# A change to a kernel

A Trainium2 kernel in Tile. Each change is traced through the code before it is run; then its result is given, and at the end why.

## The inputs

From the reference program:

~~~python
D_MODEL = 1024
BATCH = 1
SEQ = 1024
DEPTH = 2
N_MIXERS = 2
D_TOK = 3 * D_MODEL // 4
D_MEM = D_MODEL - D_TOK
HG_EXPAND = 128
HG_HEADS = D_TOK // HG_EXPAND
HG_VDIM = D_TOK // HG_HEADS
HG_CHUNK = 64
GM_CHUNK = 128
GM_GROUPS = 6
GM_GDIM = D_TOK // GM_GROUPS
MEM_LEN = 256
MEM_HEADS = 4
MEM_HDIM = D_MEM // MEM_HEADS
D_FF = -(-8 * D_MODEL // (3 * 256)) * 256
N_A = (DEPTH + 1) // 2
N_B = DEPTH // 2
EPS = 1e-6
kernel_name = "hybrid_hgrn2_gmlp_memxattn"
_first_inputs = setup_inputs
_narrow_inputs = setup_inputs
_drawn_inputs = setup_inputs
def setup_inputs(seed: int = 0) -> dict:
    key = jax.random.key(seed)
    ks = jax.random.split(key, 20)
    f32 = jnp.float32
    def nrm(k, shape, s):
        return jax.random.normal(k, shape, f32) * s
    return {
        "x": nrm(ks[0], (BATCH, SEQ, D_MODEL), 1.0),
        "mem": nrm(ks[1], (BATCH, MEM_LEN, D_MODEL), 1.0),
        "mix_norm": 1.0 + nrm(ks[2], (DEPTH, D_MODEL), 0.02),
        "mem_norm": 1.0 + nrm(ks[3], (DEPTH, D_MODEL), 0.02),
        "w_mem_kv": nrm(ks[4], (DEPTH, D_MODEL, 2 * D_MEM), D_MODEL ** -0.5),
        "w_out": nrm(ks[5], (DEPTH, D_TOK + D_MEM, D_MODEL), (D_TOK + D_MEM) ** -0.5),
        "hg_w_in": nrm(ks[6], (N_A, D_MODEL, 4 * D_TOK + D_MEM), D_MODEL ** -0.5),
        "hg_lb": nrm(ks[7], (DEPTH + 1, D_TOK), 0.5),
        "hg_onorm": 1.0 + nrm(ks[8], (N_A, D_TOK), 0.02),
        "gm_w_in": nrm(ks[9], (N_B, D_MODEL, 2 * D_TOK + D_MEM), D_MODEL ** -0.5),
        "gm_ln_g": 1.0 + nrm(ks[10], (N_B, D_TOK), 0.02),
        "gm_ln_b": nrm(ks[11], (N_B, D_TOK), 0.02),
        "gm_ws": nrm(ks[12], (N_B, GM_GROUPS, GM_CHUNK, GM_CHUNK), GM_CHUNK ** -0.5),
        "gm_bs": 1.0 + nrm(ks[13], (N_B, GM_GROUPS, GM_CHUNK), 0.02),
        "ffn_norm": 1.0 + nrm(ks[14], (DEPTH, D_MODEL), 0.02),
        "w_ffn_in": nrm(ks[15], (DEPTH, D_MODEL, 2 * D_FF), D_MODEL ** -0.5),
        "w_ffn_out": nrm(ks[16], (DEPTH, D_FF, D_MODEL), D_FF ** -0.5),
        "final_norm": 1.0 + nrm(ks[17], (D_MODEL,), 0.02),
    }
def setup_inputs(seed=0):
    import zlib
    import numpy as np
    out = dict(_first_inputs(seed))
    spreads = {}
    factors = {'mem_norm': 8.0,
     'hg_onorm': 5.107,
     'gm_ln_g': 8.0,
     'gm_ln_b': 8.0,
     'gm_bs': 6.528,
     'ffn_norm': 2.962,
     'final_norm': 2.87}
    for name, (base, spread) in spreads.items():
        noise = np.random.default_rng([zlib.crc32(name.encode()), seed]).standard_normal(out[name].shape)
        drawn = base * np.exp(spread * noise) if base else spread * noise
        out[name] = __import__('jax').numpy.asarray(drawn.astype(out[name].dtype))
    for name, factor in factors.items():
        out[name] = (out[name] * factor).astype(out[name].dtype)
    return out
def setup_inputs(seed=0):
    out = dict(_narrow_inputs(seed))
    wider = {'gm_ln_g': 8.31, 'gm_ln_b': 8.3, 'gm_bs': 6.9, 'final_norm': 3.23}
    for name, times in wider.items():
        mean = out[name].mean()
        out[name] = (mean + times * (out[name] - mean)).astype(out[name].dtype)
    return out
def setup_inputs(seed=0):
    import zlib
    import numpy as np
    out = dict(_drawn_inputs(seed))
    spreads = {}
    factors = {}
    for name, (base, spread) in spreads.items():
        noise = np.random.default_rng([zlib.crc32(name.encode()), seed]).standard_normal(out[name].shape)
        drawn = base * np.exp(spread * noise) if base else spread * noise
        out[name] = __import__('jax').numpy.asarray(drawn.astype(out[name].dtype))
    for name, factor in factors.items():
        out[name] = (out[name] * factor).astype(out[name].dtype)
    return out
~~~

## The kernel

This version passes the check below.

~~~python
from contextlib import ExitStack
import numpy as np
import concourse.bass as bass
import concourse.tile as tile
from concourse import mybir
from concourse._compat import with_exitstack
F32 = mybir.dt.float32
F32R = mybir.dt.float32r
U8 = mybir.dt.uint8
AF = mybir.ActivationFunctionType
ALU = mybir.AluOpType
AX = mybir.AxisListType
P = 128
D = 1024
S = 1024
HALF = 512
KB = D // P
D_TOK = 768
D_MEM = 256
HEADS = 6
M = 256
F_BLOCKS = 22
D_FF = F_BLOCKS * P
EPS = 1e-6
LEVELS = 7
MAIN_AHEAD = 2
LN_EXP_SET = 6
MEM_TAGS = [
    [("f", 4), ("q", 4)] * 4,
    [("k", 2), ("sc", 2), ("g", 2), ("pts", 2)] * 2,
]
C_MIX, C_MEMN, C_FFN, C_FIN, C_ON, C_LNG, C_LNB, C_LB = 0, 16, 32, 48, 56, 62, 68, 74
N_COLS = 92
U_KV = [0, 4]
U_V0 = 8
U_HEAD = 14
U_QM = [32, 40]
U_V1 = 34
U_U = 42
U_WO = [48, 56]
U_FI = [64, 130]
U_FO = [108, 174]
N_UNITS = 196
@with_exitstack
def trunk(ctx: ExitStack, tc: tile.TileContext, xT, memT, wu, cols, wT, bs, ident_in, out):
    nc = tc.nc
    const = ctx.enter_context(tc.tile_pool(name="const", bufs=1))
    xp = ctx.enter_context(tc.tile_pool(name="xp", bufs=16))
    hp = ctx.enter_context(tc.tile_pool(name="hp", bufs=32))
    wp = ctx.enter_context(tc.tile_pool(name="wp", bufs=1))
    nrm = ctx.enter_context(tc.tile_pool(name="nrm", bufs=2))
    ps_mm = ctx.enter_context(tc.tile_pool(name="ps_mm", bufs=4, space=bass.MemoryType.PSUM))
    ps_sm = ctx.enter_context(tc.tile_pool(name="ps_sm", bufs=4, space=bass.MemoryType.PSUM))
    dram = ctx.enter_context(tc.tile_pool(name="dram", bufs=1, space=bass.MemoryType.DRAM))
    def mm_ps():
        return ps_mm.tile([P, HALF], F32, name="mm", tag="mm")
    def sm_ps():
        return ps_sm.tile([P, HALF], F32, name="sm", tag="sm")
    cl = const.tile([P, N_COLS], F32, name="cl")
    nc.sync.dma_start(out=cl, in_=cols)
    mk = const.tile([P, LEVELS - 1, 256], U8, name="mk")
    ones_d = const.tile([P, P], F32, name="ones_d")
    nc.vector.memset(ones_d, 1.0 / D)
    ones_v = const.tile([P, P], F32, name="ones_v")
    nc.vector.memset(ones_v, 1.0 / P)
    gn = const.tile([P, C_LNG], F32, name="gn")
    nc.vector.tensor_scalar(gn, cl[:, :C_LNG], -0.5, None, op0=ALU.mult)
    def gain(c):
        return gn[:, c : c + 1]
    order = []
    order += [U_QM[0], U_QM[0] + 1, U_V0, U_V0 + 1]
    order += [U_KV[0] + i for i in range(4)] + [U_KV[1] + i for i in range(4)]
    for h in range(HEADS):
        if h in (2, 4):
            order += [U_V0 + h, U_V0 + h + 1]
        order += [U_HEAD + 3 * h, U_HEAD + 3 * h + 1]
    order += [U_HEAD + 3 * h + 2 for h in range(HEADS)]
    order += [U_WO[0] + i for i in range(8)]
    def ffn_order(layer):
        r = []
        for g in range(11):
            u = [U_FI[layer] + 2 * f + i for f in (2 * g, 2 * g + 1) for i in range(2)]
            if g == 0:
                r += u
            elif g < 10:
                r += u[:2] + [U_FO[layer] + 2 * g - 2, U_FO[layer] + 2 * g - 1] + u[2:]
            else:
                r += u + [U_FO[layer] + i for i in range(18, 22)]
        return r
    order += ffn_order(0)
    order += [U_V1 + i for i in range(6)] + [U_QM[1], U_QM[1] + 1] + [U_U + i for i in range(6)]
    order += [U_WO[1] + i for i in range(8)]
    order += ffn_order(1)
    ready = {}
    state = {"n": 0, "fetched": 0}
    raws = {}
    def fetch_unit():
        u = order[state["fetched"]]
        state["fetched"] += 1
        raws[u] = wp.tile([P, 1024], F32, name="raw", tag="raw", bufs=2)
        nc.sync.dma_start(out=raws[u], in_=wu[u])
    def load_unit():
        u = order[state["n"]]
        state["n"] += 1
        if u not in raws:
            fetch_unit()
        raw = raws.pop(u)
        wh = wp.tile([P, 1024], F32R, name="wh", tag="wh", bufs=5)
        nc.scalar.copy(wh, raw)
        wl = wp.tile([P, 1024], F32R, name="wl", tag="wl", bufs=5)
        nc.vector.tensor_tensor(wl, raw, wh.bitcast(F32), op=ALU.subtract)
        ready[u] = (wh, wl)
    def unit(u):
        while u not in ready:
            load_unit()
        for _ in range(MAIN_AHEAD):
            at = order.index(u) + MAIN_AHEAD
            if state["n"] <= at and state["n"] < len(order):
                load_unit()
        return ready[u]
    def split(src, name="h"):
        hi = hp.tile([P, HALF], F32R, name=name, tag="h")
        nc.scalar.copy(hi, src)
        lo = hp.tile([P, HALF], F32R, name=name, tag="h")
        nc.vector.tensor_tensor(lo, src, hi.bitcast(F32), op=ALU.subtract)
        return hi, lo
    def mm3(ps, a, b, first, last):
        (ah, al), (bh, bl) = a, b
        nc.tensor.matmul(ps, ah, bh, start=first, stop=False)
        nc.tensor.matmul(ps, ah, bl, start=False, stop=False)
        nc.tensor.matmul(ps, al, bh, start=False, stop=last)
    def cut(pair, sl):
        return pair[0][:, sl], pair[1][:, sl]
    def fm_unit(u, acts, kbs=range(KB), split_kb=None):
        w = unit(u)
        ps = mm_ps()
        kbs = list(kbs)
        for i, kb in enumerate(kbs):
            mm3(ps, cut(w, slice(kb * P, (kb + 1) * P)), acts[kb], i == 0, i == len(kbs) - 1)
        return ps
    def load_log_tables():
        nc.scalar.add_instruction(
            mybir.InstLoadActFuncSet(name=nc.get_next_instruction_name(), act_func_set_id=LN_EXP_SET, ins=[], outs=[])
        )
    class Sum:
        def __init__(self, adder=None, n=HALF, reload=True):
            self.acc, self.tail, self.adder, self.n, self.reload = None, None, adder or nc.gpsimd, n, reload
        def add(self, src, last=False):
            sq = nrm.tile([P, HALF], F32, name="sq", tag="sq" if self.acc is not None else "acc")[:, : self.n]
            square = nc.scalar.activation(sq, src, AF.Square)
            self.square = square if self.reload else None
            if self.acc is None:
                self.acc = sq
            elif last:
                self.tail = sq
            else:
                self.adder.tensor_tensor(self.acc, self.acc, sq, op=ALU.add)
        def rstd(self):
            ps = sm_ps()[:, : self.n]
            nc.tensor.matmul(ps, ones_d, self.acc, start=True, stop=self.tail is None)
            if self.tail is not None:
                nc.tensor.matmul(ps, ones_d, self.tail, start=False, stop=True)
            return rsqrt(ps, self.square, self.n)
    def rsqrt(ps, after, n=HALF):
        r = nrm.tile([P, HALF], F32, name="r", tag="r")[:, :n]
        a = nrm.tile([P, HALF], F32, name="a", tag="a")[:, :n]
        nc.vector.tensor_scalar(a, ps, EPS, None, op0=ALU.add)
        if after is not None:
            with tc.issue_after(after.ins):
                load_log_tables()
        nc.scalar.activation(r, a, AF.Ln)
        nc.scalar.activation(r, r, AF.Exp, scale=-0.5)
        nc.vector.tensor_tensor(a, a, r, op=ALU.mult)
        nc.vector.tensor_tensor(a, a, r, op=ALU.mult)
        nc.vector.scalar_tensor_tensor(r, a, -3.0, r, op0=ALU.add, op1=ALU.mult)
        return r
    def normed(xt, r, col):
        res = []
        for kb in range(KB):
            hf = nrm.tile([P, HALF], F32, name="hf", tag="hf")
            nc.vector.scalar_tensor_tensor(hf, xt[kb], gain(col + kb), r, op0=ALU.mult, op1=ALU.mult)
            res.append(split(hf))
        return res
    load_log_tables()
    xin = [[], []]
    def load_x(half):
        for kb in range(KB):
            t = xp.tile([P, HALF], F32, name="xin", tag="x")
            nc.sync.dma_start(out=t, in_=xT[kb, half])
            xin[half].append(t)
    load_x(0)
    fetch_unit()
    fetch_unit()
    load_x(1)
    ident = const.tile([P, P], F32, name="ident")
    nc.sync.dma_start(out=ident, in_=ident_in)
    acts = [None, None]
    def norm_in(half):
        s = Sum(nc.gpsimd if half else nc.vector, reload=False)
        for kb in range(KB):
            s.add(xin[half][kb])
        acts[half] = normed(xin[half], s.rstd(), C_MIX)
    norm_in(0)
    def together(*chains):
        chains = list(chains)
        while chains:
            chains = [c for c in chains if next(c, chains) is not chains]
    def attention(layer, pool, qm, b, half, into):
        both = [[], []]
        for tp in range(2):
            for j in range(2):
                hd = slice(j * 64, j * 64 + 64)
                ps = sm_ps()
                for i in range(2):
                    t = 2 * tp + i
                    nc.tensor.matmul(
                        ps[:, i * M : (i + 1) * M], qm[hd, t * P : (t + 1) * P], kT[layer][hd, b, :], start=True, stop=True
                    )
                st = pool.tile([P, 8], F32, name="st", tag="st", bufs=4)
                nc.vector.tensor_reduce(st[:, 0:2], ps.rearrange("p (i m) -> p i m", i=2), axis=AX.X, op=ALU.max)
                nc.vector.tensor_scalar(st[:, 2:4], st[:, 0:2], -0.125, None, op0=ALU.mult)
                pr = pool.tile([P, 2, M], F32, name="pr", tag="pr", bufs=4)
                for i in range(2):
                    nc.scalar.activation(
                        pr[:, i, :], ps[:, i * M : (i + 1) * M], AF.Exp, bias=st[:, 2 + i : 3 + i], scale=0.125,
                        accum_out=st[:, 4 + i : 5 + i],
                    )
                nc.vector.reciprocal(st[:, 6:8], st[:, 4:6])
                for i in range(2):
                    nc.vector.tensor_scalar(pr[:, i, :], pr[:, i, :], st[:, 6 + i : 7 + i], None, op0=ALU.mult)
                both[j].append(pr)
                yield
        po = sm_ps()
        for mb in range(2):
            for j in range(2):
                pt = sm_ps()
                for t in range(4):
                    nc.tensor.transpose(
                        pt[:, t * P : (t + 1) * P], both[j][t // 2][:, t % 2, mb * P : (mb + 1) * P], ident
                    )
                pts = pool.tile([P, HALF], F32, name="pts", tag="pts", bufs=2)
                nc.scalar.copy(pts, pt)
                nc.tensor.matmul(
                    po[j * 64 : j * 64 + 64, :], vm[layer][:, mb, b * P + j * 64 : b * P + j * 64 + 64], pts,
                    start=(mb == 0), stop=(mb == 1),
                )
                yield
        o = xp.tile([P, HALF], F32, name="mo", tag="x")
        nc.scalar.copy(o, po)
        into[half][6 + b] = o
    def out_proj(layer, heads, x_old, k_order):
        hs = [[None] * KB, [None] * KB]
        for half in range(2):
            for kb in k_order:
                hs[half][kb] = split(heads[half][kb])
        xn = [[None] * KB, [None] * KB]
        sums = [Sum(), Sum()]
        acts = [None, None]
        LAG = 3
        seq = [(i, 0) for i in range(LAG)]
        for i in range(KB):
            seq.append((i, 1))
            if i + LAG < KB:
                seq.append((i + LAG, 0))
        a_last = seq.index((KB - 1, 0))
        for n, (d, half) in enumerate(seq):
            t = xp.tile([P, HALF], F32, name="xn", tag="x")
            tc.keep_in_program_order(nc.sync.dma_start(out=t, in_=x_old[d, half]))
            ps = fm_unit(U_WO[layer] + d, hs[half], k_order)
            nc.vector.tensor_tensor(t, ps, t, op=ALU.add)
            xn[half][d] = t
            sums[half].add(t)
            if n == a_last or n == len(seq) - 1:
                acts[half] = normed(xn[half], sums[half].rstd(), C_FFN + layer * KB)
        return xn, acts
    def ffn(layer, pool, xn, acts, done):
        hid = {}
        def f_in(f, half):
            pg = fm_unit(U_FI[layer] + 2 * f, acts[half])
            pu = fm_unit(U_FI[layer] + 2 * f + 1, acts[half])
            sg = nrm.tile([P, HALF], F32, name="sq", tag="sq")
            nc.scalar.activation(sg, pg, AF.Silu)
            hf = nrm.tile([P, HALF], F32, name="hf", tag="hf")
            nc.vector.tensor_tensor(hf, pu, sg, op=ALU.mult)
            hi = pool.tile([P, HALF], F32R, name="hh", tag="hid", bufs=16)
            nc.scalar.copy(hi, hf)
            lo = pool.tile([P, HALF], F32R, name="hl", tag="hid", bufs=16)
            nc.vector.tensor_tensor(lo, hf, hi.bitcast(F32), op=ALU.subtract)
            hid[f, half] = (hi, lo)
        def f_out(g, half, last=None):
            ws = [unit(U_FO[layer] + f) for f in (2 * g, 2 * g + 1)]
            for d in range(KB):
                ps = mm_ps()
                for i in range(2):
                    mm3(ps, cut(ws[i], slice(d * P, (d + 1) * P)), hid[2 * g + i, half], i == 0, i == 1)
                nc.vector.tensor_tensor(xn[half][d], ps, xn[half][d], op=ALU.add)
                if last is not None:
                    last.add(xn[half][d])
        for g in range(11):
            if g == 0:
                for half in range(2):
                    for f in range(2):
                        f_in(f, half)
                continue
            for half in range(2):
                f_in(2 * g, half)
            if g < 10:
                for half in range(2):
                    f_out(g - 1, half)
            for half in range(2):
                f_in(2 * g + 1, half)
        for half in range(2):
            s = Sum()
            f_out(9, half)
            f_out(10, half, s)
            done(half, s.rstd())
    lb = const.tile([P, HEADS], F32, name="lb")
    oml = const.tile([P, HEADS], F32, name="oml")
    lt = const.tile([P, 24], F32, name="lt")
    l3 = cl[:, C_LB : C_LB + 18].rearrange("p (r h) -> p r h", r=3)
    nc.vector.tensor_tensor(lt[:, :6], l3[:, 0], l3[:, 1], op=ALU.max)
    nc.vector.tensor_tensor(lt[:, :6], lt[:, :6], l3[:, 2], op=ALU.max)
    le = lt[:, 6:24].rearrange("p (r h) -> p r h", r=3)
    for i in range(3):
        nc.vector.tensor_tensor(le[:, i], l3[:, i], lt[:, :6], op=ALU.subtract)
    nc.scalar.activation(lt[:, 6:24], lt[:, 6:24], AF.Exp)
    nc.vector.tensor_tensor(lt[:, :6], le[:, 0], le[:, 1], op=ALU.add)
    nc.vector.tensor_tensor(lt[:, :6], lt[:, :6], le[:, 2], op=ALU.add)
    nc.vector.reciprocal(lt[:, :6], lt[:, :6])
    nc.vector.tensor_tensor(lb, le[:, 0], lt[:, :6], op=ALU.mult)
    nc.vector.tensor_scalar(oml, lb, -1.0, 1.0, op0=ALU.mult, op1=ALU.add)
    heads = [[None] * KB, [None] * KB]
    with tc.tile_pool(name="m0", bufs=1) as mp:
        vt = {}
        def v_pair(pair, halves=(0, 1)):
            ws = [unit(U_V0 + 2 * pair), unit(U_V0 + 2 * pair + 1)]
            for half in halves:
                tiles = [xp.tile([P, HALF], F32, name="v", tag="x") for _ in range(2)]
                for t in range(4):
                    ps = mm_ps()
                    for kb in range(KB):
                        mm3(
                            ps[:, :256], cut(acts[half][kb], slice(t * P, (t + 1) * P)),
                            cut(ws[kb // 4], slice((kb % 4) * 256, (kb % 4 + 1) * 256)), kb == 0, kb == KB - 1,
                        )
                    for j in range(2):
                        nc.scalar.copy(tiles[j][:, t * P : (t + 1) * P], ps[:, j * P : (j + 1) * P])
                for j in range(2):
                    vt[2 * pair + j, half] = tiles[j]
        qm = {}
        for half in range(2):
            for b in range(2):
                ps = fm_unit(U_QM[0] + b, acts[half])
                t = xp.tile([P, HALF], F32, name="qm", tag="x")
                nc.scalar.copy(t, ps)
                qm[b, half] = t
            if half == 0:
                norm_in(1)
                mt = []
                msum = Sum(reload=False)
                for i in range(4):
                    t = xp.tile([P, HALF], F32, name="memt", tag="x")
                    nc.sync.dma_start(out=t, in_=memT[i])
                    mt.append(t)
                    msum.add(t)
                mps = sm_ps()
                nc.tensor.matmul(mps[:, :M], ones_d, msum.acc[:, :M], start=True, stop=False)
                nc.tensor.matmul(mps[:, :M], ones_d, msum.acc[:, M:], start=False, stop=True)
                mr = rsqrt(mps[:, :M], msum.square, M)
            v_pair(0, [half])
        kT, vm = [], []
        for layer in range(2):
            mh = []
            for i in range(4):
                hf = nrm.tile([P, HALF], F32, name="hf", tag="hf")
                for j in range(2):
                    sl = slice(j * M, (j + 1) * M)
                    nc.vector.scalar_tensor_tensor(
                        hf[:, sl], mt[i][:, sl], gain(C_MEMN + layer * KB + 2 * i + j), mr, op0=ALU.mult, op1=ALU.mult
                    )
                pair = [
                    mp.tile([P, HALF], F32R, name="mh", tag=MEM_TAGS[layer][2 * i + j][0], bufs=MEM_TAGS[layer][2 * i + j][1])
                    for j in range(2)
                ]
                nc.scalar.copy(pair[0], hf)
                nc.vector.tensor_tensor(pair[1], hf, pair[0].bitcast(F32), op=ALU.subtract)
                mh.append(pair)
            def macts(kb, c0, n):
                return cut(mh[kb // 2], slice((kb % 2) * M + c0, (kb % 2) * M + c0 + n))
            kt = const.tile([P, 2, M], F32, name=f"kt{layer}")
            for b in range(2):
                w = unit(U_KV[layer] + b)
                ps = mm_ps()
                for kb in range(KB):
                    mm3(ps[:, :M], cut(w, slice(kb * P, (kb + 1) * P)), macts(kb, 0, M), kb == 0, kb == KB - 1)
                nc.vector.tensor_copy(kt[:, b, :], ps[:, :M])
            v = const.tile([P, 2, M], F32, name=f"vm{layer}")
            ws = [unit(U_KV[layer] + 2), unit(U_KV[layer] + 3)]
            for b in range(2):
                ps = mm_ps()
                for kb in range(KB):
                    mm3(
                        ps[:, :M], macts(kb, b * P, P), cut(ws[kb // 4], slice((kb % 4) * M, (kb % 4 + 1) * M)),
                        kb == 0, kb == KB - 1,
                    )
                nc.vector.tensor_copy(v[:, b, :], ps[:, :M])
            kT.append(kt)
            vm.append(v)
        for l in range(LEVELS - 1):
            n = 1 << l
            t = mp.tile([P, HALF], F32, name="mkf", tag="pr", bufs=4)[:, :256]
            v = t.rearrange("p (c b n) -> p c b n", c=4, n=n)
            tc.keep_in_program_order(nc.gpsimd.memset(t, 1.0))
            for base, step, sgn in ((0, -2 * n, 1), (n - 1, 2 * n, -1)):
                nc.gpsimd.affine_select(
                    out=v, in_=v, pattern=[[0, 4], [step, 64 // n], [0, n]], compare_op=ALU.is_ge, fill=0.0,
                    base=base, channel_multiplier=sgn,
                )
            nc.gpsimd.tensor_copy(mk[:, l, :], t)
        pre = {}
        def head_in(h):
            fs, qs = [], []
            for half in range(2):
                ps = fm_unit(U_HEAD + 3 * h, acts[half])
                f = mp.tile([P, HALF], F32, name="f", tag="f", bufs=4)
                nc.scalar.activation(f, ps, AF.Sigmoid)
                nc.vector.tensor_scalar(f, f, oml[:, h : h + 1], lb[:, h : h + 1], op0=ALU.mult, op1=ALU.add)
                fs.append(f)
            for half in range(2):
                ps = fm_unit(U_HEAD + 3 * h + 1, acts[half])
                q = mp.tile([P, HALF], F32, name="q", tag="q", bufs=4)
                nc.scalar.copy(q, ps)
                qs.append(q)
            pre[h] = (fs, qs)
        def gate(h):
            for half in range(2):
                ps = fm_unit(U_HEAD + 3 * h + 2, acts[half])
                g = mp.tile([P, HALF], F32, name="g", tag="g", bufs=2)
                nc.scalar.activation(g, ps, AF.Sigmoid)
                nc.vector.tensor_tensor(g, ps, g, op=ALU.mult)
                nc.vector.tensor_tensor(heads[half][h], heads[half][h], g, op=ALU.mult)
        st = {}
        def head_mix(h, half):
            f, q = (x[half] for x in pre[h])
            v = vt[h, half]
            k = mp.tile([P, HALF], F32, name="k", tag="k", bufs=2)
            nc.vector.tensor_scalar(k, f, -1.0, 1.0, op0=ALU.mult, op1=ALU.add)
            ps = sm_ps()
            for c in range(4):
                cs = slice(c * P, (c + 1) * P)
                nc.tensor.matmul(ps[:, cs], k[:, cs], q[:, cs], start=True, stop=True)
            sc = mp.tile([P, HALF], F32, name="sc", tag="sc", bufs=2)
            nc.vector.tensor_tensor(
                sc.rearrange("p (c t) -> p c t", c=4), ps.rearrange("p (c t) -> p c t", c=4),
                ident.unsqueeze(1).broadcast_to([P, 4, P]), op=ALU.mult,
            )
            qd = q
            nc.vector.tensor_tensor(qd, q, f, op=ALU.mult)
            yield
            tot = f
            for l in range(LEVELS):
                n = 1 << l
                ps = sm_ps()
                top = l == LEVELS - 1
                for c in range(4):
                    cs = slice(c * P, c * P + (64 if top else P))
                    nc.tensor.matmul(
                        ps[: 64 if top else P, c * 64 : (c + 1) * 64], k[:, cs],
                        qd[:, c * P : (c + 1) * P].rearrange("p (b u n) -> p b u n", u=2, n=n)[:, :, 1, :],
                        start=True, stop=True,
                    )
                to = sc.rearrange("p (b u n) -> p b u n", u=2, n=n)[:, :, 1, :]
                found = ps[:, :256].rearrange("p (b n) -> p b n", n=n)
                if top:
                    nc.scalar.copy(to[:64], found[:64])
                else:
                    nc.vector.copy_predicated(to, mk[:, l, :].rearrange("p (b n) -> p b n", n=n), found)
                nb = HALF // (2 * n)
                pair = tot[:, : 2 * nb].rearrange("p (b u) -> p b u", u=2)
                for dst, u in ((qd, 1), (k, 0)):
                    view = dst.rearrange("p (b u n) -> p b u n", u=2, n=n)[:, :, u, :]
                    nc.vector.tensor_tensor(
                        view, view, pair[:, :, 1 - u : 2 - u].broadcast_to([P, nb, n]), op=ALU.mult
                    )
                new = mp.tile([P, nb], F32, name=f"tot{l}", tag=f"tot{l}", bufs=2)
                nc.vector.tensor_tensor(new, pair[:, :, 0], pair[:, :, 1], op=ALU.mult)
                tot = new
                yield
            ps = sm_ps()
            for c in range(4):
                cs = slice(c * P, (c + 1) * P)
                nc.tensor.transpose(ps[:, cs], k[:, cs], ident)
            kt = f
            nc.scalar.copy(kt, ps)
            yield
            pu = sm_ps()
            yield
            for c in range(4):
                cs = slice(c * P, (c + 1) * P)
                nc.tensor.matmul(pu[:, cs], kt[:, cs], v[:, cs], start=True, stop=True)
            po = sm_ps()
            s = st.get(h)
            for c in range(4):
                cs = slice(c * P, (c + 1) * P)
                if s is not None:
                    nc.tensor.matmul(po[:, cs], s, qd[:, cs], start=True, stop=False)
                nc.tensor.matmul(po[:, cs], v[:, cs], sc[:, cs], start=s is None, stop=True)
                new = mp.tile([P, P], F32, name="s", tag="s", bufs=4)
                if s is None:
                    nc.vector.tensor_copy(new, pu[:, cs])
                else:
                    nc.vector.scalar_tensor_tensor(
                        new, s, tot[:, c : c + 1], pu[:, cs], op0=ALU.mult, op1=ALU.add
                    )
                s = new
            st[h] = s
            yield
            sq = nrm.tile([P, HALF], F32, name="sq", tag="sq")
            square = nc.scalar.activation(sq, po, AF.Square)
            pm = sm_ps()
            nc.tensor.matmul(pm, ones_v, sq, start=True, stop=True)
            r = rsqrt(pm, square)
            o = v
            nc.vector.scalar_tensor_tensor(o, po, gain(C_ON + h), r, op0=ALU.mult, op1=ALU.mult)
            heads[half][h] = o
        for h in range(HEADS):
            if h in (2, 4):
                v_pair(h // 2)
            head_in(h)
            chains = [head_mix(h, 0), head_mix(h, 1)]
            if h < 4:
                chains.append(attention(0, mp, qm[h // 2, h % 2], h // 2, h % 2, heads))
            together(*chains)
        for h in range(HEADS):
            gate(h)
    xs = dram.tile([KB, 2, P, HALF], F32, name="xs")
    xn, acts = out_proj(0, heads, xT, [6, 7, 0, 1, 2, 3, 4, 5])
    nxt = [None, None]
    def to_layer1(half, r):
        for d in range(KB):
            nc.sync.dma_start(out=xs[d, half], in_=xn[half][d])
        nxt[half] = normed(xn[half], r, C_MIX + KB)
    with tc.tile_pool(name="f0", bufs=1) as fp:
        ffn(0, fp, xn, acts, to_layer1)
    acts = nxt
    heads = [[None] * KB, [None] * KB]
    with tc.tile_pool(name="m1", bufs=1) as mp:
        wt = mp.tile([P, HEADS, P], F32, name="wt")
        nc.sync.dma_start(out=wt, in_=wT)
        tri = nrm.tile([P, HALF], F32, name="tri", tag="acc")[:, :P]
        nc.gpsimd.memset(tri, 1.0)
        nc.gpsimd.affine_select(
            out=tri, in_=tri, pattern=[[1, P]], compare_op=ALU.is_ge, fill=0.0, base=0, channel_multiplier=-1
        )
        nc.vector.tensor_tensor(wt, wt, tri.unsqueeze(1).broadcast_to([P, HEADS, P]), op=ALU.mult)
        bg = mp.tile([P, HEADS, P], F32, name="bg")
        nc.sync.dma_start(out=bg.rearrange("p g t -> p (g t)"), in_=bs.partition_broadcast(P))
        lb128 = mp.tile([P, HEADS], F32, name="lb128")
        nc.vector.tensor_scalar(lb128, cl[:, C_LNB : C_LNB + 6], float(P), None, op0=ALU.mult)
        for i in range(2):
            ps = sm_ps()
            nc.tensor.matmul(ps[:, :384], ones_v, wt[:, 3 * i : 3 * i + 3, :], start=True, stop=True)
            for j in range(3):
                g = 3 * i + j
                nc.vector.scalar_tensor_tensor(
                    bg[:, g, :], ps[:, j * P : (j + 1) * P], lb128[:, g : g + 1], bg[:, g, :], op0=ALU.mult, op1=ALU.add
                )
        vz = [[mp.tile([P, D_TOK], F32, name="vz", tag="vz", bufs=8) for _ in range(4)] for _ in range(2)]
        bn = nrm.tile([P, HALF], F32, name="bn", tag="acc")[:, :144].rearrange("p (t c s) -> p t c s", c=3, s=6)
        for c, half in ((0, 0), (1, 0), (0, 1), (1, 1), (2, 0), (2, 1)):
            ws = [unit(U_V1 + 2 * c), unit(U_V1 + 2 * c + 1)]
            for t in range(4):
                ps = mm_ps()
                for kb in range(KB):
                    mm3(
                        ps[:, :256], cut(acts[half][kb], slice(t * P, (t + 1) * P)),
                        cut(ws[kb // 4], slice((kb % 4) * 256, (kb % 4 + 1) * 256)), kb == 0, kb == KB - 1,
                    )
                dst = vz[half][t][:, c * 256 : (c + 1) * 256]
                nc.scalar.activation(dst, ps[:, :256], AF.Gelu)
                nc.vector.bn_stats(bn[:, half * 4 + t, c, :], dst)
        qm = {}
        for b in range(2):
            for half in range(2):
                ps = fm_unit(U_QM[1] + b, acts[half])
                t = xp.tile([P, HALF], F32, name="qm", tag="x")
                nc.scalar.copy(t, ps)
                qm[b, half] = t
        mv = mp.tile([P, 8, 2], F32, name="mv")
        for t in range(8):
            nc.vector.bn_aggr(mv[:, t, :], bn[:, t].rearrange("p c s -> p (c s)"))
        va = mp.tile([P, 8], F32, name="va")
        vr = mp.tile([P, 8], F32, name="vr")
        nc.vector.tensor_scalar(va, mv[:, :, 1], EPS, None, op0=ALU.add)
        nc.scalar.activation(vr, va, AF.Ln)
        nc.scalar.activation(vr, vr, AF.Exp, scale=-0.5)
        nc.vector.tensor_tensor(va, va, vr, op=ALU.mult)
        nc.vector.tensor_tensor(va, va, vr, op=ALU.mult)
        nc.vector.tensor_scalar(va, va, -0.5, 1.5, op0=ALU.mult, op1=ALU.add)
        nc.vector.tensor_tensor(vr, vr, va, op=ALU.mult)
        sv = [[None] * HEADS, [None] * HEADS]
        for half in range(2):
            for t in range(4):
                n = half * 4 + t
                nc.vector.tensor_scalar(
                    vz[half][t], vz[half][t], mv[:, n, 0:1], vr[:, n : n + 1], op0=ALU.subtract, op1=ALU.mult
                )
            for g in range(HEADS):
                ps = sm_ps()
                for t in range(4):
                    nc.tensor.matmul(
                        ps[:, t * P : (t + 1) * P], vz[half][t][:, g * P : (g + 1) * P], wt[:, g, :],
                        start=True, stop=True,
                    )
                o = xp.tile([P, HALF], F32, name="sv", tag="x")
                nc.vector.scalar_tensor_tensor(
                    o.rearrange("p (n t) -> p n t", n=4), ps.rearrange("p (n t) -> p n t", n=4),
                    cl[:, C_LNG + g : C_LNG + g + 1], bg[:, g, :].unsqueeze(1).broadcast_to([P, 4, P]),
                    op0=ALU.mult, op1=ALU.add,
                )
                sv[half][g] = o
        for g in range(HEADS):
            for half in range(2):
                ps = fm_unit(U_U + g, acts[half])
                u = nrm.tile([P, HALF], F32, name="sq", tag="sq")
                nc.scalar.activation(u, ps, AF.Gelu)
                nc.vector.tensor_tensor(sv[half][g], sv[half][g], u, op=ALU.mult)
                heads[half][g] = sv[half][g]
            if g < 4:
                together(attention(1, mp, qm[g // 2, g % 2], g // 2, g % 2, heads))
    xn, acts = out_proj(1, heads, xs, [6, 7, 0, 1, 2, 3, 4, 5])
    def final(half, r):
        for d in range(KB):
            o = nrm.tile([P, HALF], F32, name="hf", tag="hf")
            nc.vector.scalar_tensor_tensor(o, xn[half][d], gain(C_FIN + d), r, op0=ALU.mult, op1=ALU.mult)
            nc.sync.dma_start(out=out[d, half], in_=o)
    with tc.tile_pool(name="f1", bufs=1) as fp:
        ffn(1, fp, xn, acts, final)
def _cols_unit(w, c0):
    return w[:, c0 : c0 + P].reshape(KB, P, P).transpose(1, 0, 2).reshape(P, 1024)
def _moving_units(w, c0):
    a = w[:, c0 : c0 + 256].reshape(2, 4, P, 256).transpose(0, 2, 1, 3)
    return [a[0].reshape(P, 1024), a[1].reshape(P, 1024)]
def _pack(v):
    f = {k: np.asarray(a) for k, a in v.items()}
    units = []
    for i in range(2):
        w = f["w_mem_kv"][i]
        units += [_cols_unit(w, 0), _cols_unit(w, P)] + _moving_units(w, D_MEM)
    w = f["hg_w_in"][0]
    for p in range(3):
        units += _moving_units(w, 2 * D_TOK + 256 * p)
    for h in range(HEADS):
        for part in (1, 0, 3):
            units.append(_cols_unit(w, part * D_TOK + h * P))
    units += [_cols_unit(w, 4 * D_TOK), _cols_unit(w, 4 * D_TOK + P)]
    w = f["gm_w_in"][0]
    for p in range(3):
        units += _moving_units(w, D_TOK + 256 * p)
    units += [_cols_unit(w, 2 * D_TOK), _cols_unit(w, 2 * D_TOK + P)]
    units += [_cols_unit(w, g * P) for g in range(HEADS)]
    for i in range(2):
        units += [_cols_unit(f["w_out"][i], d * P) for d in range(KB)]
    for i in range(2):
        w = f["w_ffn_in"][i]
        for j in range(F_BLOCKS):
            units += [_cols_unit(w, j * P), _cols_unit(w, D_FF + j * P)]
        units += [f["w_ffn_out"][i][j * P : (j + 1) * P] for j in range(F_BLOCKS)]
    assert len(units) == N_UNITS
    def col(a):
        return a.reshape(-1, P).T
    cols = np.concatenate(
        [col(f[n]) for n in ("mix_norm", "mem_norm", "ffn_norm", "final_norm", "hg_onorm", "gm_ln_g", "gm_ln_b", "hg_lb")],
        axis=1,
    )
    return {
        "xT": f["x"][0].T.reshape(KB, P, 2, HALF).transpose(0, 2, 1, 3),
        "memT": f["mem"][0].T.reshape(4, 2, P, M).transpose(0, 2, 1, 3).reshape(4, P, HALF),
        "wu": np.stack(units),
        "cols": cols,
        "wT": f["gm_ws"][0].transpose(2, 0, 1),
        "bs": f["gm_bs"].reshape(-1),
        "ident": np.eye(P, dtype=np.float32),
    }
def kernel(**inputs):
    import concourse.bacc as _bacc
    from concourse.bass_utils import run_bass_kernel_spmd as _run
    nc = _bacc.Bacc("TRN2", target_bir_lowering=False, num_devices=1, dynamic_dma_scratch_size=1024)
    arrays, args = {}, []
    for name, a in _pack(inputs).items():
        a = np.ascontiguousarray(a)
        arrays[f"in_{name}_dram"] = a
        args.append(nc.dram_tensor(f"in_{name}_dram", a.shape, mybir.dt.from_np(a.dtype), kind="ExternalInput").ap())
    args.append(nc.dram_tensor("out_0_dram", (KB, 2, P, HALF), F32, kind="ExternalOutput").ap())
    with tile.TileContext(nc) as tc:
        trunk(tc, *args)
    r = _run(nc, [arrays], core_ids=[0])
    got = r.results[0]["out_0_dram"]
    return got.transpose(1, 3, 0, 2).reshape(1, S, D)
~~~

## The check

Each version is built for the chip and then run in the instruction-level simulator with its race detector on. The run must end, and the outputs must be finite and agree with the reference within bounds. A version can fail by a data race, a semaphore race, a deadlock, NaN or inf, wrong values, a read of memory that it has not written, or a refusal by the build. The simulator fills memory that was never written with NaN and refuses most reads of bytes that still belong to an earlier tile. Tile gives a tile its slot at its first write; tiles of one tag take their slots in the order in which the code first writes them, while other ready work may be reordered; a deadlock over slots is found when the kernel is built.

## Change 1, to the kernel above

~~~diff
--- before.py
+++ after.py
@@ -143,10 +143,14 @@
             mybir.InstLoadActFuncSet(name=nc.get_next_instruction_name(), act_func_set_id=LN_EXP_SET, ins=[], outs=[])
         )
     class Sum:
-        def __init__(self, adder=None, n=HALF, reload=True):
+        def __init__(self, adder=None, n=HALF, reload=True, pool=nrm, tag="sq", bufs=None):
             self.acc, self.tail, self.adder, self.n, self.reload = None, None, adder or nc.gpsimd, n, reload
+            self.at = (pool, {"tag": tag} if bufs is None else {"tag": tag, "bufs": bufs})
         def add(self, src, last=False):
-            sq = nrm.tile([P, HALF], F32, name="sq", tag="sq" if self.acc is not None else "acc")[:, : self.n]
+            if self.acc is None:
+                sq = nrm.tile([P, HALF], F32, name="acc", tag="acc")[:, : self.n]
+            else:
+                sq = self.at[0].tile([P, HALF], F32, name="sq", **self.at[1])[:, : self.n]
             square = nc.scalar.activation(sq, src, AF.Square)
             self.square = square if self.reload else None
             if self.acc is None:
@@ -196,7 +200,7 @@
     nc.sync.dma_start(out=ident, in_=ident_in)
     acts = [None, None]
     def norm_in(half):
-        s = Sum(nc.gpsimd if half else nc.vector, reload=False)
+        s = Sum(nc.gpsimd, reload=False, pool=hp, tag="h") if half else Sum(nc.vector, reload=False)
         for kb in range(KB):
             s.add(xin[half][kb])
         acts[half] = normed(xin[half], s.rstd(), C_MIX)
@@ -357,7 +361,7 @@
             if half == 0:
                 norm_in(1)
                 mt = []
-                msum = Sum(reload=False)
+                msum = Sum(reload=False, pool=mp, tag="f", bufs=4)
                 for i in range(4):
                     t = xp.tile([P, HALF], F32, name="memt", tag="x")
                     nc.sync.dma_start(out=t, in_=memT[i])
~~~

### Trace

1. The hunks.
- Hunk 1: `Sum` gains `pool`, `tag`, `bufs`. The first square stays in `nrm` under tag "acc". Later squares come from `self.at[0]` under the given tag. The defaults `nrm`, "sq" give the old allocation.
- Hunk 2: `norm_in(1)` takes its 7 later squares, F32 [128, 512], from `hp`, tag "h" (32 slots, shared with the F32R tiles of `split`). `norm_in(0)` is unchanged.
- Hunk 3: `msum` takes its 3 later squares from `mp`, tag "f", `bufs=4`.
No PSUM tile, semaphore or index changes.

2. Defaults. `Sum()` in `out_proj` and `ffn` calls `nrm.tile(..., name="sq", tag="sq")` as before. The first tile's name changes from "sq" to "acc", and its tag is still given explicitly. Those call sites allocate what they did before.

3. Do the "h" slots run out in `norm_in(1)`?
- `acts[0]` holds 8 × 2 = 16 slots and stays live until `gate(5)`. That leaves 16.
- kb=0 writes "acc". kb=1 takes the 17th slot, kb=4 at most the 20th, kb=7 at most the 23rd.
- Each square has one writer, `nc.scalar.activation(sq, src, AF.Square)`, and one reader, `self.adder.tensor_tensor(self.acc, self.acc, sq, op=ALU.add)`. `last` is never passed, so no square survives as `tail`.
- `normed` then needs 16 slots for `acts[1]`, bringing the total to 32, so all 7 squares must be released by then.
- `hi` is written from `hf`, `hf` reads `r`, and `r` comes from the matmul on `self.acc`, which follows the seventh add. Every reader of a square has therefore finished before the first `split` write.
- The adds need only the squares and `acc`. No cycle forms.

4. Does write order within tag "h" block anything? Code order is `acts[0]`, the squares, `acts[1]`. The squares now come after the last `lo` of `acts[0]`. That write depends on `xin[0]`, the "hf" ring and `r`, none of which waits on half 1.
- "acc" (2 slots): `norm_in(0)` releases its tile after the `rstd` matmul, `norm_in(1)` holds one, `msum` takes the other.
- The change removes users from the "sq" ring and adds none.

5. Do the "f" slots run out?
- `msum`: i=0 writes "acc", and i=1, 2, 3 take three of four "f" slots. Each is released after its GpSimd add.
- The next "f" writers are the layer-0 `mh` tiles. `MEM_TAGS[0]` alternates ("f", 4), ("q", 4), so index `2 * i` for i=0..3 gives four "f" tiles, all live through the K/V matmuls.
- `pair[0]` is copied from `hf`, which reads `mr`. `mr` comes from the matmuls on `msum.acc`, which follow the third add. The slots are free by then.
- `bufs=4` agrees with `MEM_TAGS` and `head_in`. `mp` is the open pool "m0" at that line.
- `msum.square` is None because `reload=False`, so `rsqrt` skips `issue_after`.

6. Space. The new tiles are 512 × 4 = 2048 bytes per partition, equal to the existing "h" and "f" tiles. No tag grows and no tag is added.

7. Are the new operands legal?
- ScalarE writes fp32 to SBUF, and GpSimd reads two SBUF inputs. No PSUM operand reaches GpSimd, which the Trainium skill ("GPSIMD Engine Reference") says has no PSUM access.
- Does an F32 tile in a tag of F32R tiles matter? No matmul reads a square: `rstd` reads `self.acc` only. Each later F32R tile is wholly rewritten by `nc.scalar.copy(hi, src)` or the subtract before `mm3` reads it.
- Tag "f" already mixes F32R `mh` with F32 `f`. For "h" the mix is new, and the Trainium skill does not say how the builder treats it. The printed lines show equal sizes and separate tiles.

8. Unwritten reads and races.
- `n` is HALF in both sums, so `[:, : self.n]` is the whole tile. The Square writes all of it before the add reads it under the same name.
- Slot reuse runs from the GpSimd read to the ScalarE or VectorE write of the next tile. It is ordered by the data chain of steps 3 and 5 as well as by Tile's release.
- Successive adds into `acc` are elementwise on the same partitions. The warning in the Trainium skill ("GPSIMD Engine Reference") about cores reading partitions that another core wrote is not triggered.
- The arithmetic and the order of the adds are unchanged, so the values stay the same.

9. Weighing. No certain fault was found. The riskiest new access is the seven squares in the "h" ring, which must reach exactly 32 live tiles right after. The `rstd` matmul on `self.acc` closes it, because it puts every add before the first `acts[1]` write. The remaining risk is a builder refusal over the dtype mix in "h", or a slot deadlock under a shifted schedule, and the printed lines show neither. The version is expected to pass.

Verdict before the run: it passes the check (chance of passing: 90 in 100).

### Result

The version passed the check.

## Why change 1 passed

A near version deadlocked:

~~~text
DeadlockException: Deadlock detected!
Tile sq_385 (needed by I-386, InstActivation from kernel.py::154) is waiting for a slot of tag 'h' of pool 'hp' (bufs=32); all of that tag's slots are held by h_161, h_163, h_167, h_169, h_173, h_175, h_179, h_181, h_185, h_187, h_191, h_193, h_197, h_199, h_203, h_205, h_333, h_335, h_339, h_341, h_345, h_347, h_351, h_353, h_357, h_359, h_363, h_365, h_369, h_371, h_375, h_377.
Tile wh_797 (needed by I-798, InstTensorCopy from kernel.py::109) is waiting for a slot of tag 'wh' (without tag= or offset=, a tile's tag is its name) of pool 'wp' (bufs=5); all of that tag's slots are held by wh_411, wh_417, wh_726, wh_758, wh_791.
[cut]
~~~

From that version to this one:

~~~diff
--- before.py
+++ after.py
@@ -144,12 +144,12 @@
         )
     class Sum:
-        def __init__(self, adder=None, n=HALF, reload=True, pool=nrm, tag="sq"):
+        def __init__(self, adder=None, n=HALF, reload=True, pool=nrm, tag="sq", bufs=None):
             self.acc, self.tail, self.adder, self.n, self.reload = None, None, adder or nc.gpsimd, n, reload
-            self.pool, self.tag = pool, tag
+            self.at = (pool, {"tag": tag} if bufs is None else {"tag": tag, "bufs": bufs})
         def add(self, src, last=False):
             if self.acc is None:
                 sq = nrm.tile([P, HALF], F32, name="acc", tag="acc")[:, : self.n]
             else:
-                sq = self.pool.tile([P, HALF], F32, name="sq", tag=self.tag)[:, : self.n]
+                sq = self.at[0].tile([P, HALF], F32, name="sq", **self.at[1])[:, : self.n]
             square = nc.scalar.activation(sq, src, AF.Square)
             self.square = square if self.reload else None
@@ -362,5 +362,5 @@
                 norm_in(1)
                 mt = []
-                msum = Sum(reload=False, pool=hp, tag="h")
+                msum = Sum(reload=False, pool=mp, tag="f", bufs=4)
                 for i in range(4):
                     t = xp.tile([P, HALF], F32, name="memt", tag="x")
~~~

The weak place is tag "h" of `hp`, `bufs=32`. `acts[0]` and `acts[1]` each hold 8 × 2 = 16 slots until `gate(5)`. The deciding rule comes from the check's description and the message: tiles of one tag are first written in code order, and each needs a free slot.

The 7 squares of `norm_in(1)` stand in both versions and are safe in "h". They are written while other tiles hold only 16 slots, and `nc.tensor.matmul(ps, ones_d, self.acc, ...)` puts every add before the first write of `acts[1]`.

`msum` comes after `norm_in(1)`. The near version had `msum = Sum(reload=False, pool=hp, tag="h")`, and `sq_385`, likely its first later square, found all 32 slots held: h_161 to h_205 and h_333 to h_377, 16 each, likely `acts[0]` and `acts[1]`. Their release needs the head weights, which queue behind the `U_KV` units in the 5 "wh" slots. Those units are released by matmuls on `mh`, which needs `mr`, which needs `msum.acc`. The wait of `wh_797` fits that cycle; the rest of the message is cut.

`pool=mp, tag="f", bufs=4` breaks it. The 3 squares take unused "f" slots, and the four `mh` tiles of that tag depend on `mr`, so they follow the last add.

The trace in hindsight. Steps 3 and 5 decided it. Step 3 counted 16 + 16 = 32 live "h" tiles and placed all 7 adds before `acts[1]`. Step 5 fitted 3 squares into 4 "f" slots, freed before the four `mh` tiles through `mr`. The trace did not spell out that a full "h" leaves no room for `msum`, which the near version's deadlock shows.

Step 7 left the mix of F32 and F32R tiles in "h" resting on unknown builder behaviour; the build accepted it. The slot deadlock doubted in step 9 did not occur at build. The chip was not run.

To carry over. When a short-lived scratch tile is moved into another tag, count that tag's live tiles at the point in code order where the scratch tile is first written. If the tag is full there, check whether the holders' last readers depend, through data or another ring such as "wh", on the scratch tile's result.
